# A change to a kernel

A Trainium2 kernel in Tile. Each change is traced through the code before it is run; then its result is given, and at the end why.

## The inputs

From the reference program:

~~~python
D_MODEL = 1024
BATCH = 1
SEQ = 512
DEPTH = 1
DN_HEADS = 4
DN_HEAD_DIM = 128
DN_WIDTH = DN_HEADS * DN_HEAD_DIM
DN_CONV = 5
DN_CHUNK = 64
N_DIR = 2
SWA_Q_HEADS = 8
SWA_KV_HEADS = 2
SWA_HEAD_DIM = 64
SWA_WIDTH = SWA_Q_HEADS * SWA_HEAD_DIM
SWA_KV_WIDTH = SWA_KV_HEADS * SWA_HEAD_DIM
WINDOW = 128
BLOCK = 128
ROPE_THETA = 10000.0
EPS = 1e-6
MIX_WIDTH = DN_WIDTH + SWA_WIDTH
SPLITS = (DN_WIDTH, DN_WIDTH, DN_WIDTH, DN_WIDTH, N_DIR * DN_HEADS, N_DIR * DN_HEADS,
          SWA_WIDTH, SWA_KV_WIDTH, SWA_KV_WIDTH, SWA_WIDTH)
IN_WIDTH = 4 * DN_WIDTH + 2 * N_DIR * DN_HEADS + 2 * SWA_WIDTH + 2 * SWA_KV_WIDTH
MIX_WIDTH_2 = D_MODEL
ATT_WIDTH = MIX_WIDTH_2 // 2
GMLP_WIDTH = MIX_WIDTH_2 - ATT_WIDTH
ATT_HEAD_DIM = 64
N_ATT_HEADS = ATT_WIDTH // ATT_HEAD_DIM
N_GMLP_GROUPS = 8
GMLP_GROUP_DIM = GMLP_WIDTH // N_GMLP_GROUPS
CHUNK = 128
Q_BLOCK = 128
D_FF = 2816
CONV_WIDTH = 3
Q_END = ATT_WIDTH
K_END = 2 * ATT_WIDTH
V_END = 3 * ATT_WIDTH
def setup_inputs(seed=0):
    out = dict(first_inputs(seed))
    for name, value in second_inputs(seed + 1).items():
        if name != "x":
            out[name + "_2"] = value
    return out
def setup_inputs(seed=0):
    import zlib
    import numpy as np
    out = dict(_drawn_inputs(seed))
    spreads = {}
    factors = {'norm_w': 3.627,
     'dn_out_norm_w': 5.81,
     'swa_q_norm_w': 8.0,
     'swa_k_norm_w': 8.0,
     'swa_sinks': 8.0,
     'norm_mix_g_2': 3.922,
     'gmlp_norm_g_2': 31.745,
     'norm_ffn_g_2': 13.064,
     'conv_b_2': 27.709,
     'norm_final_g_2': 21.596,
     'b_spatial_2': 4.2,
     'b_forget_2': 3.957}
    for name, (base, spread) in spreads.items():
        noise = np.random.default_rng([zlib.crc32(name.encode()), seed]).standard_normal(out[name].shape)
        drawn = base * np.exp(spread * noise) if base else spread * noise
        out[name] = __import__('jax').numpy.asarray(drawn.astype(out[name].dtype))
    for name, factor in factors.items():
        out[name] = (out[name] * factor).astype(out[name].dtype)
    return out
~~~

## The kernel

This version passes the check below. Parts that the changes do not touch are left out, as marked.

~~~python
from contextlib import ExitStack
import numpy as np
import concourse.bass as bass
import concourse.tile as tile
from concourse import mybir
F32 = mybir.dt.float32
F32R = mybir.dt.float32r
BF16 = mybir.dt.bfloat16
AF = mybir.ActivationFunctionType
ALU = mybir.AluOpType
AX = mybir.AxisListType.X
PSUM = bass.MemoryType.PSUM
EPS = 1e-6
NEG = 1e30
NT = 4
KD = 8
DN_H = 4
# ... lines 18 to 34 left out
        c[i, 768 + i] = 1.0
        c[32 + i, 768 + i] = 1.0
    return c
# ... lines 38 to 43 stand in the diff
        self.ends = {}
        self.psum = set()
        self.table = 0
        self.seen = {}
        self.marks = {}
# ... lines 49 to 52 left out
    def region(ap):
        dims = [list(d) for d in ap.ap]
        row = max(1, int(np.prod(ap.tensor.shape[1:])))
        p, lo = divmod(ap.offset, row)
        span = sum((n - 1) * abs(s) for s, n in dims[1:])
        return p, p + (dims[0][1] - 1) * max(1, dims[0][0] // row) + 1, lo, lo + span + 1
    def last(self, ap, writes):
        p, q, lo, hi = self.region(ap)
        t = 0.0
        for (w, a, b, c, d), end in self.seen.get(ap.tensor.name, {}).items():
            if end > t and a < q and p < b and c < hi and lo < d and (w or not writes):
# ... lines 64 to 85 left out
        self.marks[name] = self.when(*aps) if aps else 0.0
    def give(self, tag, *tiles):
        self.back.append((max([self.now] + [e for t in tiles for e in self.seen.get(t.tensor.name, {}).values()]), tag))
# ... lines 89 to 113 left out
        self.streams, self.name, self.engine = streams, name, engine
# ... lines 115 to 153 left out
class FeatureMajor:
# ... lines 155 to 158 left out
    def at(self, s, k):
# ... lines 160 to 164 left out
def build(tc, a, out, dbg=None):
    with ExitStack() as ctx:
        _build(ctx, tc, a, out, dbg or (lambda *_: None))
def _build(ctx, tc, a, out, dbg):
    nc = tc.nc
    const = ctx.enter_context(tc.tile_pool(name="const", bufs=1))
    big = ctx.enter_context(tc.tile_pool(name="big", bufs=1))
    wp = ctx.enter_context(tc.tile_pool(name="wp", bufs=1))
# ... lines 173 to 175 left out
    S = Streams()
    PE, A, V, G, SP = (Engine(S, n, e) for n, e in (("pe", nc.tensor), ("act", nc.scalar), ("dve", nc.vector),
                                                     ("pool", nc.gpsimd), ("dma", nc.sync)))
    act = A.activation
    def pick(n, *choice):
        return min(choice, key=lambda c: max(S.now, S.ends.get(c[0].name, 0.0)) + c[1] + c[2] * n)[0]
    def copy(o, i):
        e = pick(o.free_size(), (A, 170, 0.7), (V, 130, 1.04))
# ... lines 184 to 189 stand in the diff
        PE.matmul(o, lhsT, rhs, start=start, stop=stop)
    def transpose(o, i):
        k = i.shape[0]
        PE.transpose(o, i, ident[0:k, 0:k])
    def get(tag, name, shape, dtype=F32):
        yield tag, 1
        return take(tag, name, shape, dtype)
    def get_all(tag, names, shape, dtype=F32):
        yield tag, len(names)
        return [take(tag, n, shape, dtype) for n in names]
    def take(tag, name, shape, dtype):
        if tag in ("mm", "dn", "sc"):
# ... lines 202 to 204 left out
        if tag in ("quad", "slot"):
            return big.tile(list(shape), dtype, tag=tag, name=name, bufs=ROOMS[tag])
        return tp.tile(list(shape), dtype, tag=tag, name=name, bufs=ROOMS[tag])
# ... lines 208 to 214 stand in the diff
        else:
            copy(hi, src)
        (lo_engine or V).tensor_tensor(lo, src, hi.bitcast(F32), op=ALU.subtract)
    def rsqrt(o, i):
        G.tensor_tensor(o, i, bc(mhalf, (128, i.shape[-1])), op=ALU.pow)
    class Weights:
# ... lines 221 to 227 left out
        def add(self, name, src, cols, kt, engines=None):
            for g in range((kt + 1) // 2):
                self.jobs.append((name, g, src, cols, min(2, kt), (engines or "VVVV")[g % 4]))
        def load(self):
            name, g, src, cols, kk, eng = self.jobs.pop(0)
            n = sum(c for _, c in cols)
            t = wp.tile([128, kk, n], F32, tag="wr", name=f"{name}r{g}", bufs=self.RAW)
            at = 0
            for c0, c in cols:
                SP.dma_start(out=t[:, :, at:at + c],
                             in_=src[g * 256:g * 256 + 128 * kk, c0:c0 + c].rearrange("(k p) c -> p k c", p=128))
                at += c
            self.nraw += 1
            self.raw.append((name, g, t, [128, kk, n], eng))
        def cut(self):
# ... lines 243 to 251 stand in the diff
        def pump(self):
            while self.jobs and self.nraw < self.RAW:
                self.load()
# ... lines 255 to 269 left out
    def gemm_fm(p, name, c0, act_t, kt=8, last=False, tok=slice(0, 512)):
        for k in range(kt):
            w = W.take(name, k // 2)
            for i, (sw, sx) in enumerate(PRODUCTS):
                mm(p[:, tok], w[sw][:, k % 2, c0:c0 + 128], act_t.at(sx, k)[:, tok],
# ... lines 275 to 298 left out
    cf = const.tile([128, 800], F32, name="cf")
# ... lines 300 to 314 left out
    ident = cf[:, 0:128]
# ... lines 316 to 332 left out
    sink = vec("sink", a["swa_sinks"], 8)
# ... lines 334 to 354 left out
    for g_ in range(4):
# ... lines 356 to 378 left out
    def norm(t, src, wv, dst, mark, parts=None):
        yield S.last(src, True)
        xs = yield from get("slot", f"{mark}{t}_xs", [128, 1024])
        ss = tiny(1, f"{mark}{t}_ss")
# ... lines 383 to 387 left out
        r = tiny(1, f"{mark}{t}_r")
        rsqrt(r, ss)
        if parts is None:
# ... lines 391 to 395 left out
        yield from to_features(xs, t, dst, 0, 8)
        S.give("slot", xs)
        S.mark(f"{mark}{t}", dst.span(0, 0, 4, slice(t * 128, t * 128 + 128)), dst.span(1, 4, 4, slice(t * 128, t * 128 + 128)))
    def softplus(o, y, n, name):
        def t_(x):
            return tmp("spx", [128, n], f"{name}_{x}", 6)
        ay = t_("ay")
        V.scalar_tensor_tensor(out=ay, in0=y, scalar=-1.0, in1=y, op0=ALU.mult, op1=ALU.max)
        e = t_("e")
        act(e, ay, AF.Exp, scale=-1.0)
        d = t_("d")
        V.tensor_scalar(d, e, 2.0, None, op0=ALU.add)
        V.reciprocal(d, d)
# ... lines 409 to 414 left out
        for k in range(7, 0, -1):
            V.scalar_tensor_tensor(out=pl, in0=pl, scalar=1.0 / (2 * k + 1), in1=s2, op0=ALU.add, op1=ALU.mult)
        V.scalar_tensor_tensor(out=pl, in0=pl, scalar=1.0, in1=s, op0=ALU.add, op1=ALU.mult)
# ... lines 418 to 451 stand in the diff
            out_ = o[:, rows[0] * 128:256]
            if b == 0:
                mm(out_, w, e[k][:, c:c + n], start=True, stop=False)
            mm(out_[0:64], w[:, 0:64], e[nb + k][:, c:c + n], start=False, stop=False)
# ... lines 456 to 463 stand in the diff
        A.copy(o, p[0:64])
        V.tensor_tensor(o, o, p[64:128], op=ALU.add)
    xn = FeatureMajor()
    identb = const.tile([128, 128], BF16, name="identb")
# ... lines 468 to 474 stand in the diff
        for _ in range(2):
            q = yield from get("quad", f"xn{_}", [128, 2, 4, 512], F32R)
            xn.add(q, 4)
        for t in range(NT):
            S.start(1, norm(t, big_x[:, t, :], nw1, xn, "xn"))
        yield S.when(row)
        for j in range(2):
            c = slice(j * 512, (j + 1) * 512)
            p = yield from get("sc", f"nw1p{j}", [128, 512])
            mm(p, one, row[:, c], start=True, stop=True)
            V.tensor_copy(nw1[:, c], p)
            S.give("sc", p)
        S.give("slot", row)
        S.mark("nw1")
        yield "xn1"
        V.tensor_copy(identb, ident)
# ... lines 491 to 497 stand in the diff
        V.tensor_copy(c1, p)
        S.give("dn", p)
        yield "xn3"
        S.give("quad", big_x)
        S.give("slot", nw1)
    bd = const.tile([128, NT, 16], F32, name="bd")
    beta = const.tile([128, 32], F32, name="beta")
    gs = const.tile([128, 64], F32, name="gs")
    eg = const.tile([128, 64], F32, name="eg")
    gd = const.tile([128, 32], F32, name="gd")
    neg = const.tile([128, 32], F32, name="neg")
    gt = const.tile([64, 128], F32R, name="gt")
    big_t = {}
    def dhn(ap):
        return ap.rearrange("p (e n) -> p e n", n=4)
    def gates():
        yield "bd"
        y = const.tile([128, 32], F32, name="gy")
        V.tensor_tensor(dhn(y), bd[:, :, 8:16].rearrange("p n e -> p e n"),
                        bc(dtb.unsqueeze(2), (128, 8, 4)), op=ALU.add)
        be = const.tile([128, 32], F32, name="be")
        act(dhn(be), bd[:, :, 0:8].rearrange("p n e -> p e n"), AF.Exp, scale=-1.0)
        ea = const.tile([128, 8], F32, name="ea")
        act(ea, alog, AF.Exp)
        g = const.tile([128, 32], F32, name="g")
        softplus(g, y, 32, "spg")
        V.scalar_tensor_tensor(out=dhn(g), in0=dhn(g), scalar=-1.0, in1=bc(ea.unsqueeze(2), (128, 8, 4)),
                               op0=ALU.mult, op1=ALU.mult)
        V.tensor_scalar(beta, be, 1.0, None, op0=ALU.add)
        V.reciprocal(beta, beta)
        yield S.when(g)
        p = yield from get("dn", "pg", [128, 64])
# ... lines 530 to 532 left out
        V.tensor_copy(gs, p)
        S.give("dn", p)
        yield S.when(gs)
        p = yield from get("dn", "pgt", [32, 128])
        transpose(p, gs[:, 0:32])
        V.tensor_copy(gt[0:32, :], p)
        V.tensor_tensor(gt[32:64, :], p, gt[0:32, :].bitcast(F32), op=ALU.subtract)
        S.give("dn", p)
        dbg("gs", gs, (128, 64))
        big_t["at"] = at = yield from get("quad", "at", [128, 4, 2, 4, 128])
        yield S.when(gt)
        for h in range(DN_H):
            for d in range(2):
# ... lines 546 to 554 stand in the diff
            act(at[:, 2 * i:2 * i + 2], at[:, 2 * i:2 * i + 2], AF.Exp, scale=-1.0)
        S.mark("decay")
        act(eg, gs, AF.Exp)
        V.tensor_tensor(gd, gs[:, 32:64], gs[:, 0:32], op=ALU.subtract)
        act(gd, gd, AF.Exp)
        V.tensor_scalar(neg, eg[:, 0:32], -1.0, None, op0=ALU.mult)
    swkv, swo = [], []
    swq, swz, zt = [], [], []
    kqv = {}
    def conv(p, m, c):
        act(c, p, AF.Copy, scale=c1[:, 2 * 12 + m:2 * 12 + m + 1])
        u = yield from get("e", "tap", [128, 512])
        act(u[:, 2:512], p[:, 0:510], AF.Copy, scale=c1[:, m:m + 1])
        G.tensor_tensor(c[:, 2:512], c[:, 2:512], u[:, 2:512], op=ALU.add)
        S.give("e", u)
        for j in (1, 3, 4):
            d = j - 2
            lo, hi = max(0, -d), 512 - max(0, d)
            V.scalar_tensor_tensor(out=c[:, lo:hi], in0=p[:, lo + d:hi + d],
                                   scalar=c1[:, j * 12 + m:j * 12 + m + 1], in1=c[:, lo:hi],
# ... lines 575 to 579 left out
    def tokens_by_columns(name, dst, func):
        for m in range(2):
            for t in range(NT):
                p = yield from get("mm", f"{name}p{m}{t}", [128, 256])
                yield from gemm_tm(p, f"{name}{m}", t, xn, last=t == NT - 1)
# ... lines 585 to 598 left out
    def products_1():
        kv = yield from get("e", "swk", [128, NT, 128])
# ... lines 601 to 611 left out
        kq = yield from get("quad", "kq", [128, DN_H, 2, 512])
        kqv["kq"] = kq
        for part, c in (("k", 1), ("q", 0), ("v", 2)):
# ... lines 615 to 621 left out
            for h in range(DN_H):
                p = yield from get(("mm", "sc")[h % 2], f"pd{part}{h}", [128, 512])
                yield from gemm_fm(p, f"{part}{h // 2}", (h % 2) * 128, xn, last=h % 2 == 1)
                dst = kqv["v"][h // 2][:, h % 2, :] if part == "v" else kq[:, h, 1 - c, :]
# ... lines 626 to 641 left out
        for m in range(4):
            p = yield from get("mm", f"swzp{m}", [128, 512])
            yield from gemm_fm(p, f"swz{m // 2}", m % 2 * 128, xn, last=m % 2 == 1)
# ... lines 645 to 648 left out
        for _ in range(2):
            S.give("quad", xn.blocks[4 * _][0])
        S.start(9, products_2())
    dsc = const.tile([128, 2, 16], F32, name="dsc")
    ske = const.tile([128, 16], F32, name="ske")
    ssq = const.tile([128, 16], F32, name="ssq")
    def sums(src, o, name):
        sq = yield from get("e", f"{name}_sq", [128, 512])
        act(sq, src, AF.Square)
        yield S.when(sq)
        p = yield from get("dn", f"{name}_ss", [128, 4])
        for n in range(4):
            mm(p[:, n:n + 1], sq[:, n * 128:(n + 1) * 128], ones[:, 0:1], start=True, stop=True)
        S.give("e", sq)
        V.tensor_scalar(o, p, EPS, None, op0=ALU.add)
        S.give("dn", p)
    def dn_keys(h):
        yield f"k{h}"
        yield "decay"
        if "lt" not in big_t:
            big_t["lt"] = None
            big_t["lt"] = yield from get("quad", "lt", [128, 32, 128])
            S.mark("lt")
# ... lines 672 to 686 stand in the diff
                V.scalar_tensor_tensor(out=lt[:, m, :], in0=p[:, n, :], scalar=dsc[:, d, h * 4 + n:h * 4 + n + 1],
                                       in1=at[:, h, d, n, :], op0=ALU.mult, op1=ALU.mult)
        S.give("dn", p)
        S.mark(f"lt{h}", lt[:, h * 4:h * 4 + 4, :], lt[:, 16 + h * 4:20 + h * 4, :])
    def dn_queries(h):
        yield f"q{h}"
        yield f"lt{h}"
        at, kq = big_t["at"], kqv["kq"]
        yield from sums(kq[:, h, 1, :], ssq[:, h * 4:h * 4 + 4], f"sq{h}")
        p = yield from get("dn", f"pkq{h}", [128, 4, 128])
        for n in range(4):
            mm(p[:, n, :], kq[:, h, 0, n * 128:(n + 1) * 128], kq[:, h, 1, n * 128:(n + 1) * 128], start=True, stop=True)
        for d in range(2):
            V.tensor_tensor(at[:, h, d], at[:, h, d], p, op=ALU.mult)
            G.tensor_tensor(at[:, h, d], at[:, h, d], bc((triup, trilow)[d].unsqueeze(1), (128, 4, 128)), op=ALU.mult)
        S.give("dn", p)
        S.mark(f"at{h}", at[:, h])
    def dn_values(pr):
# ... lines 705 to 708 left out
        rk = tiny(8, f"rk{pr}")
        rsqrt(rk, ske[:, c])
        V.tensor_mul(rk, rk, ske[:, c])
        yield "merged"
        if "vk" not in big_t:
            big_t["vk"] = None
            big_t["vk"] = yield from get("quad", "vk", [128, 4, 8, 128])
# ... lines 716 to 765 left out
        V.transpose(out=ud.rearrange("p m i -> p i m"), in_=xi)
        V.transpose(out=xd.rearrange("p m c -> p c m"), in_=xi.rearrange("p i c -> p c i"))
# ... lines 768 to 791 left out
        V.transpose(out=xd.rearrange("p m c -> p (m c)"), in_=ud.rearrange("p m c -> p (m c)"))
# ... lines 793 to 874 left out
    def dn_chain(pr, tag):
# ... lines 876 to 878 left out
        kq, vr, kt, z, at = kqv["kq"], big_t["vr", pr], big_t["kt", pr], big_t["z"], big_t["at"]
# ... lines 880 to 885 left out
        for step in range(4):
# ... lines 887 to 894 left out
            if step:
# ... lines 896 to 908 left out
                for x, (i, d) in enumerate(chains):
                    n, j, c = job[x]
                    scale = eg[:, d * 16 + c:d * 16 + c + 1]
# ... lines 912 to 961 left out
    mix_d, mix_s = FeatureMajor(), FeatureMajor()
    def dn_gate():
        for pr in range(2):
            yield f"o{pr}"
        for t in (kqv["kq"], big_t["at"], big_t["z"], big_t["vk"]):
# ... lines 967 to 969 left out
        mix_d.add(q, 4)
        sc = {}
        for pr in range(2):
            o, c = big_t["o", pr], slice(pr * 8, pr * 8 + 8)
            ss = tiny(8, f"oss{pr}")
            for i in range(2):
                sq = yield from get("e", f"osq{pr}{i}", [128, 4, 128])
                act(sq, o[:, i * 4:i * 4 + 4, :], AF.Square)
                V.reduce_sum(ss[:, i * 4:i * 4 + 4], sq, axis=AX)
                S.give("e", sq)
            rq = tiny(8, f"rqo{pr}")
            rsqrt(rq, ssq[:, c])
            V.tensor_scalar(rq, rq, 128.0 ** -0.5, None, op0=ALU.mult)
            rq2 = tiny(8, f"rqq{pr}")
            V.tensor_mul(rq2, rq, rq)
            V.tensor_mul(ss, ss, rq2)
            V.tensor_scalar(ss, ss, 1.0 / 128, EPS, op0=ALU.mult, op1=ALU.add)
            rsqrt(rq2, ss)
            V.tensor_mul(rq, rq, rq2)
            sc[pr] = rq
        for t in range(NT):
# ... lines 991 to 999 stand in the diff
            yield from to_features(g_, t, mix_d, 0, 4)
            S.give("e", g_)
        S.mark("mixd", mix_d.span(0, 0, 4, slice(0, 512)), mix_d.span(1, 0, 4, slice(0, 512)))
        for t in (*zt, big_t["o", 0], big_t["o", 1]):
            S.give("slot", t)
    trig = cf[:, 512:768].rearrange("p (s n c) -> p s n c", s=2, n=4)
    rqs = const.tile([128, NT, 8], F32, name="rqs")
    nrqs = const.tile([128, NT, 8], F32, name="nrqs")
    sw = {}
    def rope_tables(wv, name):
        cw = yield from get("e", name, [128, 2, NT, 2, 32])
        for half in range(2):
            tt(cw[:, 0, :, half, :], trig[:, 0], bc(wv[:, half * 32:half * 32 + 32].unsqueeze(1), (128, NT, 32)), ALU.mult)
            tt(cw[:, 1, :, half, :], trig[:, 1], bc(wv[:, 32 - half * 32:64 - half * 32].unsqueeze(1), (128, NT, 32)),
               ALU.mult)
        return cw
    def rope(x, cw, u):
        shape = (128, x.shape[1], x.shape[2], 32)
        for half in range(2):
            tt(u[:, half], x[:, :, :, 32 - half * 32:64 - half * 32], bc(cw[:, 1, :, half].unsqueeze(2), shape), ALU.mult)
        tt(x, x, bc(cw[:, 0].rearrange("p n a c -> p n (a c)").unsqueeze(2), shape[:3] + (64,)), ALU.mult)
        for half in range(2):
            h = slice(half * 32, half * 32 + 32)
            tt(x[:, :, :, h], x[:, :, :, h], u[:, half], (ALU.subtract, ALU.add)[half])
    def swa_rotate():
# ... lines 1025 to 1029 left out
        ss = tiny(8, "swk_ss")
# ... lines 1031 to 1042 left out
        for n in range(NT):
# ... lines 1044 to 1046 left out
            ss = tiny(8, f"swq_ss{n}")
# ... lines 1048 to 1058 left out
    def swa_keys():
        yield "merged"
        yield "krot"
        kah = yield from get("slot", "kah", [128, 2, 512], F32R)
        kal = yield from get("slot", "kal", [64, 2, 512], F32R)
        sw["kah"], sw["kal"] = kah, kal
        for n in range(NT):
            kd = yield from get("e", f"sw_kd{n}", [128, 2, 2, 64])
            k = swkv[0][:, n, :].rearrange("p (h c) -> p h c", h=2)
            pick(256, (V, 70, 1.04), (G, 100, 2.2)).tensor_copy(kd, bc(k.unsqueeze(2), (128, 2, 2, 64)))
            yield S.when(kd)
            p = yield from get("sc", f"sw_kp{n}", [128, 2, 128])
# ... lines 1071 to 1074 left out
            copy(kah[:, :, tok], p)
            V.tensor_tensor(kal[:, :, tok], p[0:64], kah[0:64, :, tok].bitcast(F32), op=ALU.subtract)
            S.give("sc", p)
            yield 0
        S.give("e", swkv[0])
        S.mark("kah", kah, kal)
    def swa_queries():
        yield "kah"
        qs = yield from get("quad", "qs", [128, NT, 4, 2, 128], F32R)
        sw["qs"] = qs
        for n in range(NT):
            yield f"qrot{n}"
            p = yield from get("sc", f"sw_qp{n}", [128, 4, 128])
            for j in range(4):
                transpose(p[:, j, :], swq[n // 2][:, n % 2, j * 128:(j + 1) * 128])
            for e in range(2):
                half = p[64 * e:64 * e + 64]
                copy(qs[0:64, n, :, e, :], half)
                V.tensor_tensor(qs[64:128, n, :, e, :], half, qs[0:64, n, :, e, :].bitcast(F32), op=ALU.subtract)
            S.give("sc", p)
            S.mark(f"qs{n}", qs[:, n])
            if n % 2:
                S.give("slot", swq[n // 2])
# ... lines 1098 to 1137 stand in the diff
                S.start(3, swa_finish(n))
    def swa_finish(n):
        yield "swz"
        if n == 0:
            q = yield from get("quad", "mxs", [128, 2, 4, 512], F32R)
            mix_s.add(q, 4)
# ... lines 1144 to 1146 left out
        so = swo[0][:, :, tok]
        tt(so, so, swz[0][:, :, tok], ALU.mult)
        hi, lo = (mix_s.span(s, 0, 4, tok) for s in range(2))
        copy(hi, so)
        tt(lo, so, hi.bitcast(F32), ALU.subtract)
        S.mark(f"mixs{n}", hi, lo)
        if n == NT - 1:
            for t in (sw["kah"], sw["kal"], swkv[1]):
                S.give("slot", t)
            for t in (sw["qs"], swo[0]):
                S.give("quad", t)
    res = {}
    def add_part(name, qt, t, act_t, last, ss=None):
        p = yield from get("mm", f"{name}p{t}{qt}", [128, 256])
        yield from gemm_tm(p, f"{name}{qt}", t, act_t, 4, last)
        xs = res["x"][:, t, qt * 256:(qt + 1) * 256]
# ... lines 1163 to 1184 stand in the diff
            S.start(1, then(t, ss[:, t, :]))
    def products_2():
        res["x"] = yield from get("quad", "xr", [128, NT, 1024])
        for t in range(NT):
            SP.dma_start(out=res["x"][:, t, :], in_=a["x"][0, t * 128:(t + 1) * 128, :])
        nw2 = yield from get("slot", "nw2", [128, 1024])
        SP.dma_start(out=nw2, in_=a["norm_mix_g_2"][0:1, :].to_broadcast([128, 1024]))
        xn.blocks = []
# ... lines 1193 to 1199 stand in the diff
        yield "xm3"
        S.give("slot", nw2)
    ff = const.tile([128, 8, NT], F32, name="ff")
    c2 = const.tile([128, 176], F32, name="c2")
    vg, uu, vv, att = [], [], [], []
    mix_a, mix_g = FeatureMajor(), FeatureMajor()
    qkb = {}
    def conv_weights():
        r2 = tmp("ks", [128, 128], "r2", 5)[0:88]
        SP.dma_start(out=r2, in_=a["conv_w_2"][0, 0:2].rearrange("j (m p) -> (j m) p", p=128))
        r3 = tmp("ks", [128, 128], "r3", 5)[0:88]
# ... lines 1211 to 1213 left out
        p = yield from get("dn", "pc2", [128, 176])
# ... lines 1215 to 1217 left out
        S.give("dn", p)
    def products_3():
# ... lines 1220 to 1222 left out
        for m in range(2):
            for t in range(NT):
# ... lines 1225 to 1227 left out
                yield from gemm_tm(p, f"vg{m}", t, xn, last=t == NT - 1)
# ... lines 1229 to 1246 left out
        S.start(3, fa_attend_all(iter([(h, j) for h in range(8) for j in range(2)])))
        for g_ in range(4):
# ... lines 1249 to 1277 left out
    def fa_proj(g_):
        qk = yield from get("quad", f"qk{g_}", [128, 4, 2, 512], F32R)
        qa, ka, qb, kb = qk[:, 0], qk[:, 1], qk[0:68, 2], qk[0:68, 3]
        G.memset(qk[64:68, 2:4].bitcast(F32), 1.0)
        p = yield from get("mm", f"pq{g_}", [128, 512])
        yield from gemm_fm(p, f"qk{g_}", 0, xn)
        for hh in range(2):
            src = p[64 * hh:64 * hh + 64, :]
            act(qa[0:64, hh, :], src, AF.Copy, scale=0.125)
            V.scalar_tensor_tensor(out=qa[64:128, hh, :], in0=src, scalar=0.125, in1=qa[0:64, hh, :].bitcast(F32),
                                   op0=ALU.mult, op1=ALU.subtract)
        G.tensor_copy(qb[0:64], qa[0:64].bitcast(F32))
        S.give("mm", p)
        p = yield from get("mm", f"pk{g_}", [128, 512])
        yield from gemm_fm(p, f"qk{g_}", 128, xn, last=True)
        for hh in range(2):
            src = p[64 * hh:64 * hh + 64, :]
            A.copy(ka[0:64, hh, :], src)
            A.copy(ka[64:128, hh, :], src)
            V.tensor_tensor(kb[0:64, hh, :], src, ka[0:64, hh, :].bitcast(F32), op=ALU.subtract)
        S.give("mm", p)
        yield "cs"
        for hh in range(2):
            h = 2 * g_ + hh
            G.dma_start(out=qb[64:66, hh, :], in_=qkb["cs"][h:64:32, :])
            G.dma_start(out=kb[66:68, hh, :], in_=qkb["cs"][64 + h:128:32, :])
        if g_ == 3:
            S.give("e", qkb["cs"])
        qkb[g_] = (qa, ka, qb, kb)
        S.mark(f"qk{g_}", qk)
    fa_left = [4] * 4
# ... lines 1309 to 1315 stand in the diff
            g_, hh = divmod(h, 2)
            yield f"qk{g_}"
            qa, ka, qb, kb = qkb[g_]
            rows = slice(64 * hh, 64 * hh + 64)
            def score(i, p):
                n = 2 * j + i
                w_ = (n + 1) * 128
                tok = slice(n * 128, n * 128 + 128)
# ... lines 1324 to 1340 stand in the diff
                S.give("quad", qa)
                S.start(3, fa_finish(g_))
    def fa_finish(g_):
        if g_ == 0:
            q = yield from get("quad", "mxa", [128, 2, 4, 512], F32R)
            mix_a.add(q, 4)
            S.mark("mxa")
        yield "mxa"
        src = att[g_ // 2][:, g_ % 2, :]
        hi, lo = (mix_a.at(s, g_) for s in range(2))
        copy(hi, src)
        tt(lo, src, hi.bitcast(F32), ALU.subtract)
        S.mark(f"mixa{g_}", hi, lo)
    def spatial():
# ... lines 1355 to 1360 left out
        vss = const.tile([128, NT, 8], F32, name="vss")
        vsf = vss.rearrange("p n g -> p (n g)")
        for t in range(2):
            sq = qd[:, 2 + t]
            act(sq.rearrange("p a c -> p (a c)"), vg[t].rearrange("p a c -> p (a c)"), AF.Square)
            V.reduce_sum(vsf[:, t * 16:t * 16 + 16], sq.rearrange("p a (b c) -> p (a b) c", b=2), axis=AX)
        V.tensor_scalar(vsf, vsf, 1.0 / 64, EPS, op0=ALU.mult, op1=ALU.add)
# ... lines 1368 to 1383 left out
        for gg in range(8):
            p = yield from get("dn", f"psg{gg}", [128, 4, 64])
# ... lines 1386 to 1391 left out
            S.give("dn", p)
# ... lines 1393 to 1395 left out
        mix_g.add(q, 4)
        yield S.when(*uu)
        for t in range(NT):
            dbg(f"mixbs{t}", uu[t // 2][:, t % 2, :], (128, 512))
            yield from to_features(uu[t // 2][:, t % 2, :], t, mix_g, 0, 4)
        for t in (*vg, *uu):
            S.give("slot", t)
        S.mark("mixg", mix_g.span(0, 0, 4, slice(0, 512)), mix_g.span(1, 0, 4, slice(0, 512)))
    xd_ = [dram.tile([128, 1024], F32, name=f"xd{t}") for t in range(NT)]
    xf = FeatureMajor()
    def products_4():
        nw3 = yield from get("slot", "nw3", [128, 1024])
        SP.dma_start(out=nw3, in_=a["norm_ffn_g_2"][0:1, :].to_broadcast([128, 1024]))
        def then(t, parts):
# ... lines 1410 to 1416 stand in the diff
        yield "xf3"
        yield 0
        S.give("slot", nw3)
        for t in (mix_a.blocks[0][0], mix_g.blocks[0][0], res["x"]):
            S.give("quad", t)
    ffa = FeatureMajor()
    def conv3(p, m, c):
        act(c, p, AF.Identity, scale=c2[:, 88 + m:89 + m], bias=c2[:, 132 + m:133 + m])
# ... lines 1425 to 1428 left out
    def products_5():
        for m in range(FF_T):
# ... lines 1431 to 1436 left out
            pa = yield from get("mm", f"fa{m}", [128, 512])
            pg = yield from get("dn", f"fg{m}", [128, 512])
            halves = [slice(0, 512)] if m else [slice(0, 256), slice(256, 512)]
            for hi, tok in enumerate(halves):
                if m == 0:
                    yield f"xf{2 * hi}"
                    yield f"xf{2 * hi + 1}"
# ... lines 1444 to 1467 left out
    def products_6():
# ... lines 1469 to 1474 left out
        for half in range(2):
# ... lines 1476 to 1492 left out
            for t in range(NT):
# ... lines 1494 to 1500 left out
                junk = yield from get("e", f"fj{half}{t}", [128, 512])
                act(junk, xs, AF.Square, accum_out=fss[:, t, half:half + 1])
                S.give("e", junk)
                if half == 1:
                    ms = tiny(1, f"fms{t}")
                    V.tensor_tensor(ms, fss[:, t, 0:1], fss[:, t, 1:2], op=ALU.add)
                    V.tensor_scalar(ms, ms, 1.0 / 1024, EPS, op0=ALU.mult, op1=ALU.add)
                    r = tiny(1, f"fr{t}")
# ... lines 1509 to 1523 left out
    for pr in range(2):
        S.start(2, dn_chain(pr, ("dn", "sc")[pr]))
    S.start(3, dn_gate())
# ... lines 1527 to 1534 stand in the diff
_INS = [
    "x", "norm_w", "w_in", "dn_conv_w", "dn_a_log", "dn_dt_bias", "dn_out_norm_w", "swa_q_norm_w",
    "swa_k_norm_w", "swa_sinks", "w_out", "norm_mix_g_2", "w_in_2", "b_forget_2", "gmlp_norm_g_2",
# ... lines 1538 to 1540 left out
def kernel(**inputs):
# ... lines 1542 to 1545 left out
    for name in _INS:
        v = np.ascontiguousarray(inputs[name])
        arrays[f"in_{name}"] = v
        aps[name] = nc.dram_tensor(f"in_{name}", v.shape, mybir.dt.from_np(v.dtype), kind="ExternalInput").ap()
    arrays["in_cf"] = shape_constants()
    aps["cf"] = nc.dram_tensor("in_cf", (128, 800), F32, kind="ExternalInput").ap()
# ... lines 1552 to 1556 left out
~~~

## The check

Each version is built for the chip and then run in the instruction-level simulator with its race detector on. The run must end, and the outputs must be finite and agree with the reference within bounds. A version can fail by a data race, a semaphore race, a deadlock, NaN or inf, wrong values, a read of memory that it has not written, or a refusal by the build. The simulator fills memory that was never written with NaN and refuses most reads of bytes that still belong to an earlier tile. Tile gives a tile its slot at its first write; tiles of one tag take their slots in the order in which the code first writes them, while other ready work may be reordered; a deadlock over slots is found when the kernel is built. The race detector takes semaphore waits and drains, with what follows from them, as order. Queue order serves between TensorE's matmuls and transposes, except in the row-tile case below; on another engine it does not order a compute instruction's write after an earlier compute instruction's read, whatever the distance. It also counts as data races, when nothing orders them, two engines on one PSUM bank and 32-partition quadrant, reads included; two matmuls from different row tiles of one tiling mode into one bank and quadrant; and two Pool instructions in which different Q7 cores both read or both write the same 16 partitions, the cores being counted from each operand's start partition. A wait on an engine's compute instruction covers its earlier compute instructions. Most reads of SBUF or PSUM bytes last written under another tensor's name are refused, padding included.

## Change 1, to the kernel above

~~~diff
--- before.py
+++ after.py
@@ -38,6 +38,9 @@
 ROOMS = dict(quad=6, slot=10, mm=2, dn=2, sc=4, e=12)
 TABLES = {AF.Exp: 1, AF.Silu: 2, AF.Gelu_apprx_tanh: 3}
 SLACK = 1200
+WK = 4
+BIAS = 0
+BIAS2 = 0
 class Streams:
     def __init__(self):
         self.now = 0.0
@@ -184,6 +187,11 @@
         (e.copy if e is A else e.tensor_copy)(o, i)
     def tt(o, x, y, op):
         pick(o.free_size(), (V, 70, 1.04), (G, 100, 2.2)).tensor_tensor(o, x, y, op=op)
+    def scaled(o, x, factor):
+        if pick(o.free_size(), (V, 70, 0.52), (A, 170, 0.7)) is V:
+            V.tensor_scalar(o, x, factor, None, op0=ALU.mult)
+        else:
+            act(o, x, AF.Copy, scale=factor)
     def bc(ap, shape):
         return ap.to_broadcast(list(shape))
     def mm(o, lhsT, rhs, start, stop):
@@ -208,7 +216,7 @@
     def tmp(tag, shape, name, bufs, dtype=F32):
         return tp.tile(list(shape), dtype, tag=tag, name=name, bufs=bufs)
     def tiny(n, name):
-        return tmp(f"tg{n}", [128, n], name, {1: 16, 2: 4, 4: 8, 8: 16}[n])
+        return tmp(f"tg{n}", [128, n], name, {1: 16, 2: 24, 4: 8, 8: 16}[n])
     def split(hi, lo, src, lo_engine=None):
         if lo_engine is G:
             A.copy(hi, src)
@@ -243,9 +251,9 @@
             name, g, t, shape, eng = self.raw.pop(0)
             hi = wp.tile(shape, F32R, tag="wh", name=f"{name}h{g}", bufs=self.HI)
             lo = wp.tile(shape, F32R, tag="wl", name=f"{name}l{g}", bufs=self.HI)
-            e = pick(hi.free_size(), (A, 170, 0.7), (V, 70, 0.52))
+            e = pick(hi.free_size(), (A, 170, 0.7), (V, 70 + BIAS2, 0.52))
             (e.copy if e is A else e.tensor_copy)(hi, t)
-            tt(lo, t, hi.bitcast(F32), ALU.subtract)
+            pick(hi.free_size(), (V, 70 + BIAS, 1.04), (G, 100, 2.2)).tensor_tensor(lo, t, hi.bitcast(F32), op=ALU.subtract)
             self.nhi += 1
             self.nraw -= 1
             self.ready[name, g] = (hi, lo)
@@ -418,34 +426,39 @@
         m = t_("m")
         V.tensor_scalar(m, y, 0.0, None, op0=ALU.max)
         V.scalar_tensor_tensor(out=o, in0=pl, scalar=2.0, in1=m, op0=ALU.mult, op1=ALU.add)
-    def softmax_pair(name, nblk, score, numerators, weights, dst):
-        p = yield from get_all("sc", [f"{name}_s{i}" for i in range(2)], [128, 512])
-        e = yield from get_all("e", [f"{name}_e{i}" for i in range(2)], [128, 512])
+    def softmax_pair(name, nblk, score, numerators, normalise, weights, dst):
+        e = []
         for i in range(2):
-            score(i, p[i])
-        den = numerators(p, e)
-        for i in range(2):
-            w_ = nblk[i] * 128
-            V.tensor_scalar(e[i][:, 0:w_], e[i][:, 0:w_], den[i], None, op0=ALU.mult)
+            p = yield from get("sc", f"{name}_s{i}", [128, 512])
+            x = yield from get("e", f"{name}_e{i}", [128, 512])
+            e.append(x)
+            score(i, p)
+            numerators(i, p, x)
+            S.give("sc", p)
+        normalise(e)
         blocks, at = [], 0
         for b in range(nblk[1]):
             rows = [i for i in range(2) if b < nblk[i]]
             blocks.append((at % 512, len(rows) * 128, at // 512, rows))
             at += len(rows) * 128
+        nb = (at + 511) // 512
         yield S.when(*e)
+        p = yield from get_all("sc", [f"{name}_t{i}" for i in range(nb)], [128, 512])
         for b, (c, _, k, rows) in enumerate(blocks):
             for i in rows:
                 transpose(p[k][:, c:c + 128], e[i][:, b * 128:(b + 1) * 128])
                 c += 128
         for x in e:
             S.give("e", x)
-        nb = (at + 511) // 512
         e = yield from get_all("e", [f"{name}_{x}{i}" for x in "hl" for i in range(nb)], [128, 512], F32R)
         for k in range(nb):
             w_ = min(512, at - 512 * k)
             copy(e[k][:, 0:w_], p[k][:, 0:w_])
             V.tensor_tensor(e[nb + k][:, 0:w_], p[k][:, 0:w_], e[k][:, 0:w_].bitcast(F32), op=ALU.subtract)
-        o = p[1][:, 256:512] if at <= 768 else p[0][:, 0:256]
+        c = 256 if 0 < at % 512 <= 256 else 0
+        o = p.pop()[:, c:c + 256]
+        for x in p:
+            S.give("sc", x)
         yield S.when(*e)
         for b, (c, n, k, rows) in enumerate(blocks):
             w = weights(b)
@@ -456,8 +469,7 @@
             if b:
                 mm(out_, w, e[k][:, c:c + n], start=False, stop=b == nblk[1] - 1)
         dst(o)
-        for x in p:
-            S.give("sc", x)
+        S.give("sc", o)
         for x in e:
             S.give("e", x)
     def add_halves(o, p):
@@ -468,7 +480,6 @@
     maskl = const.tile([128, 128], BF16, name="maskl")
     maskr = const.tile([128, 128], BF16, name="maskr")
     sel = const.tile([64, 32], F32R, name="sel")
-    nsel = const.tile([64, 32], F32R, name="nsel")
     c1 = const.tile([128, 68], F32, name="c1")
     nsink = const.tile([128, 8], F32, name="nsink")
     def setup():
@@ -491,7 +502,6 @@
         V.tensor_scalar(maskl, triup, -1.0, NEG, op0=ALU.add, op1=ALU.mult)
         V.tensor_scalar(maskr, trilow, -1.0, NEG, op0=ALU.add, op1=ALU.mult)
         V.tensor_copy(sel, cf[0:64, 768:800])
-        V.tensor_scalar(nsel, cf[0:64, 768:800], -1.0, None, op0=ALU.mult)
         V.tensor_scalar(nsink, sink, -1.0, None, op0=ALU.mult)
         p = yield from get("dn", "pc1", [128, 68])
         transpose(p, r1[0:68, :])
@@ -546,9 +556,15 @@
                 p = yield from get("dn", f"pf{h}{d}", [128, 4, 128])
                 for n in range(4):
                     col = d * 16 + h * 4 + n
-                    mm(p[:, n, :], bc(sel[:, col:col + 1], (64, 128)), gt, start=True, stop=False)
-                    mm(p[:, n, :], gt, bc(nsel[:, col:col + 1], (64, 128)), start=False, stop=True)
-                act(at[:, h, d], p, AF.Abs)
+                    mm(p[:, n, :], bc(sel[:, col:col + 1], (64, 128)), gt, start=True, stop=True)
+                for n in range(4):
+                    col = d * 16 + h * 4 + n
+                    if pick(128, (A, 170, 0.7), (V, 200, 2.08)) is A:
+                        act(at[:, h, d, n], p[:, n, :], AF.Abs, bias=gs[:, col:col + 1], scale=-1.0)
+                    else:
+                        V.tensor_scalar(at[:, h, d, n], p[:, n, :], gs[:, col:col + 1], None, op0=ALU.subtract)
+                        V.scalar_tensor_tensor(out=at[:, h, d, n], in0=at[:, h, d, n], scalar=-1.0, in1=at[:, h, d, n],
+                                               op0=ALU.mult, op1=ALU.max)
                 S.give("dn", p)
                 yield 0
         for i in range(2):
@@ -672,15 +688,20 @@
         yield "lt"
         lt, at, kq = big_t["lt"], big_t["at"], kqv["kq"]
         c = slice(h * 4, h * 4 + 4)
-        yield from sums(kq[:, h, 0, :], ske[:, c], f"sk{h}")
+        p = yield from get("dn", f"pkk{h}", [128, 4, 128])
+        for n in range(4):
+            k = kq[:, h, 0, n * 128:(n + 1) * 128]
+            mm(p[:, n, :], k, k, start=True, stop=True)
+        junk = yield from get("e", f"kj{h}", [128, 4, 128])
+        for n in range(4):
+            V.scalar_tensor_tensor(out=junk[:, n, :], in0=p[:, n, :], scalar=1.0, in1=ident, op0=ALU.mult, op1=ALU.mult,
+                                   accum_out=ske[:, h * 4 + n:h * 4 + n + 1])
+        S.give("e", junk)
+        V.tensor_scalar(ske[:, c], ske[:, c], EPS, None, op0=ALU.add)
         r2 = tiny(4, f"rk2{h}")
         V.reciprocal(r2, ske[:, c])
         V.tensor_tensor(dsc[:, :, c], beta.rearrange("p (d m) -> p d m", d=2)[:, :, c],
                         bc(r2.unsqueeze(1), (128, 2, 4)), op=ALU.mult)
-        p = yield from get("dn", f"pkk{h}", [128, 4, 128])
-        for n in range(4):
-            k = kq[:, h, 0, n * 128:(n + 1) * 128]
-            mm(p[:, n, :], k, k, start=True, stop=True)
         for d in range(2):
             for n in range(4):
                 m = d * 16 + h * 4 + n
@@ -991,9 +1012,13 @@
             g_ = yield from get("e", f"gdn{t}", [128, 512])
             for h in range(DN_H):
                 j = (h % 2) * 4 + t
-                V.scalar_tensor_tensor(out=g_[:, h * 128:(h + 1) * 128], in0=big_t["o", h // 2][:, j, :],
-                                       scalar=sc[h // 2][:, j:j + 1],
-                                       in1=zt[t // 2][:, t % 2, h * 128:(h + 1) * 128], op0=ALU.mult, op1=ALU.mult)
+                o, f = big_t["o", h // 2][:, j, :], sc[h // 2][:, j:j + 1]
+                zh, gh = zt[t // 2][:, t % 2, h * 128:(h + 1) * 128], g_[:, h * 128:(h + 1) * 128]
+                if pick(128, (V, 70, 1.04), (A, 170, 0.7)) is V:
+                    V.scalar_tensor_tensor(out=gh, in0=o, scalar=f, in1=zh, op0=ALU.mult, op1=ALU.mult)
+                else:
+                    act(gh, o, AF.Copy, scale=f)
+                    tt(gh, gh, zh, ALU.mult)
             dbg(f"mixd0{t}", g_[:, 0:256], (128, 256))
             dbg(f"mixd1{t}", g_[:, 256:512], (128, 256))
             yield S.when(g_)
@@ -1098,40 +1123,40 @@
             yield 0
     left = [4] * NT
     def swa_worker(units):
-        for n, m in units:
+        for n, h in units:
             yield "kah"
             yield f"qs{n}"
             yield "swo"
             lo, hi = max(0, n - 1), min(NT, n + 2)
-            kv, nb = m // 2, hi - lo
+            kv, nb = h // 4, hi - lo
             kah, kal, qs = sw["kah"], sw["kal"], sw["qs"]
             def score(i, p):
                 keys = slice(lo * 128, hi * 128)
                 dst = p[:, 0:nb * 128]
-                mm(dst, qs[:, n, m, i, :], kah[:, kv, keys], start=True, stop=False)
-                mm(dst, qs[0:64, n, m, i, :], kal[:, kv, keys], start=False, stop=False)
+                mm(dst, qs[:, n, h // 2 + i, h % 2, :], kah[:, kv, keys], start=True, stop=False)
+                mm(dst, qs[0:64, n, h // 2 + i, h % 2, :], kal[:, kv, keys], start=False, stop=False)
                 if n > 0:
                     mm(p[:, 0:128], identb, maskl, start=False, stop=n == NT - 1)
                 if n < NT - 1:
                     mm(p[:, (nb - 1) * 128:nb * 128], identb, maskr, start=False, stop=True)
-            def numerators(p, e):
-                h = 2 * m
-                mx, nmx, den, es = (tiny(2, f"sw_{x}{n}{m}") for x in ("mx", "nm", "dn", "es"))
-                for i in range(2):
-                    V.reduce_max(mx[:, i:i + 1], p[i][:, 0:nb * 128], axis=AX)
-                    V.tensor_scalar(nmx[:, i:i + 1], mx[:, i:i + 1], nrqs[:, n, h + i:h + i + 1],
-                                    nsink[:, h + i:h + i + 1], op0=ALU.mult, op1=ALU.min)
-                    act(e[i][:, 0:nb * 128], p[i][:, 0:nb * 128], AF.Exp, bias=nmx[:, i:i + 1],
-                        scale=rqs[:, n, h + i:h + i + 1], accum_out=den[:, i:i + 1])
-                V.tensor_tensor(es, nmx, sink[:, h:h + 2], op=ALU.add)
+            mx, nmx, den, es = (tiny(2, f"sw_{x}{n}{h}") for x in ("mx", "nm", "dn", "es"))
+            def numerators(i, p, e):
+                V.reduce_max(mx[:, i:i + 1], p[:, 0:nb * 128], axis=AX)
+                V.tensor_scalar(nmx[:, i:i + 1], mx[:, i:i + 1], nrqs[:, n, h + 2 * i:h + 2 * i + 1],
+                                nsink[:, h + 2 * i:h + 2 * i + 1], op0=ALU.mult, op1=ALU.min)
+                act(e[:, 0:nb * 128], p[:, 0:nb * 128], AF.Exp, bias=nmx[:, i:i + 1],
+                    scale=rqs[:, n, h + 2 * i:h + 2 * i + 1], accum_out=den[:, i:i + 1])
+            def normalise(e):
+                V.tensor_tensor(es, nmx, sink[:, h:h + 3:2], op=ALU.add)
                 act(es, es, AF.Exp)
                 V.tensor_tensor(den, den, es, op=ALU.add)
                 V.reciprocal(den, den)
-                return [den[:, i:i + 1] for i in range(2)]
+                for i in range(2):
+                    scaled(e[i][:, 0:nb * 128], e[i][:, 0:nb * 128], den[:, i:i + 1])
             def dst(o):
-                for i in range(2):
-                    add_halves(swo[0][64 * i:64 * i + 64, m, n * 128:n * 128 + 128], o[:, i * 128:i * 128 + 128])
-            yield from softmax_pair(f"sw{n}{m}", (nb, nb), score, numerators,
+                add_halves(swo[0][64 * (h % 2):64 * (h % 2) + 64, h // 2:h // 2 + 2, n * 128:n * 128 + 128],
+                           o.rearrange("p (i c) -> p i c", i=2))
+            yield from softmax_pair(f"sw{n}{h}", (nb, nb), score, numerators, normalise,
                                     lambda b: swkv[1][:, lo + b, kv].rearrange("p a c -> p (a c)"), dst)
             left[n] -= 1
             if left[n] == 0:
@@ -1163,22 +1188,23 @@
         V.tensor_tensor(xs, xs, p, op=ALU.add)
         S.give("mm", p)
         if ss is not None:
-            junk = tmp("jk", [128, 256], f"{name}j{t}{qt}", 1)
+            junk = yield from get("e", f"{name}j{t}{qt}", [128, 256])
             act(junk, xs, AF.Square, accum_out=ss[:, t, qt:qt + 1])
+            S.give("e", junk)
     def out_proj(name, first, second, marks, normed, then):
         yield marks[0]
         for qt in range(4):
             for t in range(NT):
                 yield from add_part(f"{name}{first[0]}", qt, t, first[1], t == NT - 1)
         ss = const.tile([128, NT, 4], F32, name=f"{name}ss")
-        for m in marks[1]:
-            yield m
+        for t in range(NT):
+            for m in marks[1][t]:
+                yield m
+            for qt in range(2):
+                yield from add_part(f"{name}{second[0]}", qt, t, second[1], t == NT - 1, ss)
         for i in range(2):
             q = yield from get("quad", f"{name}n{i}", [128, 2, 4, 512], F32R)
             normed.add(q, 4)
-        for qt in range(2):
-            for t in range(NT):
-                yield from add_part(f"{name}{second[0]}", qt, t, second[1], t == NT - 1, ss)
         for t in range(NT):
             for qt in (2, 3):
                 yield from add_part(f"{name}{second[0]}", qt, t, second[1], t == NT - 1, ss)
@@ -1193,7 +1219,7 @@
         def then(t, parts):
             dbg(f"xb{t}", res["x"][:, t, :], (128, 1024))
             yield from norm(t, res["x"][:, t, :], nw2, xn, "xm", parts)
-        yield from out_proj("wo", ("d", mix_d), ("s", mix_s), ("mixd", [f"mixs{t}" for t in range(NT)]), xn, then)
+        yield from out_proj("wo", ("d", mix_d), ("s", mix_s), ("mixd", [[f"mixs{t}"] for t in range(NT)]), xn, then)
         for m in (mix_d, mix_s):
             S.give("quad", m.blocks[0][0])
         S.start(9, products_3())
@@ -1309,7 +1335,7 @@
     def fa_attend_all(units):
         yield "vv"
         yield from two(att, "att")
-        for _ in range(2):
+        for _ in range(WK):
             S.start(4, fa_worker(units))
     def fa_worker(units):
         for h, j in units:
@@ -1324,17 +1350,16 @@
                 mm(p[:, 0:w_], qa[:, hh, tok], ka[:, hh, 0:w_], start=True, stop=False)
                 mm(p[:, 0:w_], qb[:, hh, tok], kb[:, hh, 0:w_], start=False, stop=False)
                 mm(p[:, n * 128:w_], identb, maskr, start=False, stop=True)
-            def numerators(p, e):
-                nmx, den = (tiny(2, f"fa_{x}{h}{j}") for x in ("nm", "dn"))
-                for i in range(2):
-                    w_ = (2 * j + i + 1) * 128
-                    V.reduce_max(nmx[:, i:i + 1], p[i][:, 0:w_], axis=AX, negate=True)
-                    act(e[i][:, 0:w_], p[i][:, 0:w_], AF.Exp, bias=nmx[:, i:i + 1], accum_out=den[:, i:i + 1])
-                V.reciprocal(den, den)
-                return [den[:, i:i + 1] for i in range(2)]
+            nmx, den = (tiny(2, f"fa_{x}{h}{j}") for x in ("nm", "dn"))
+            def numerators(i, p, e):
+                w_ = (2 * j + i + 1) * 128
+                V.reduce_max(nmx[:, i:i + 1], p[:, 0:w_], axis=AX, negate=True)
+                act(e[:, 0:w_], p[:, 0:w_], AF.Exp, bias=nmx[:, i:i + 1], accum_out=den[:, i:i + 1])
+                V.reciprocal(den[:, i:i + 1], den[:, i:i + 1])
+                scaled(e[:, 0:w_], e[:, 0:w_], den[:, i:i + 1])
             def dst(o):
                 add_halves(att[g_ // 2][rows, g_ % 2, j * 256:j * 256 + 256], o)
-            yield from softmax_pair(f"fa{h}{j}", (2 * j + 1, 2 * j + 2), score, numerators,
+            yield from softmax_pair(f"fa{h}{j}", (2 * j + 1, 2 * j + 2), score, numerators, lambda e: None,
                                     lambda b: vv[b][:, h].rearrange("p a c -> p (a c)"), dst)
             fa_left[g_] -= 1
             if fa_left[g_] == 0:
@@ -1410,7 +1435,7 @@
             dbg(f"xc{t}", res["x"][:, t, :], (128, 1024))
             yield from norm(t, res["x"][:, t, :], nw3, xf, "xf", parts)
             SP.dma_start(out=xd_[t], in_=res["x"][:, t, :])
-        yield from out_proj("wp", ("g", mix_g), ("a", mix_a), ("mixg", [f"mixa{t}" for t in range(NT)]), xf, then)
+        yield from out_proj("wp", ("g", mix_g), ("a", mix_a), ("mixg", [[f"mixa{g_}" for g_ in range(4)]] * NT), xf, then)
         for t in (*att, *vv):
             S.give("slot", t)
         S.start(9, products_5())
@@ -1527,8 +1552,8 @@
     S.start(6, swa_rotate())
     S.start(6, swa_keys())
     S.start(6, swa_queries())
-    swa_units = iter([(n, m) for n in range(NT) for m in range(4)])
-    for _ in range(2):
+    swa_units = iter([(n, h) for n in range(NT) for h in (0, 1, 4, 5)])
+    for _ in range(WK):
         S.start(5, swa_worker(swa_units))
     S.start(9, products_1())
     S.run()
~~~

### Trace

1. Hunks in order.
 - New constants `WK = 4`, `BIAS = 0`, `BIAS2 = 0`.
 - `scaled`: a multiply on V or A, by `pick`.
 - `tiny(2)` goes from 4 to 24 buffers (tag `tg2`).
 - `cut`: biases of 0, and `tt` written out.
 - `softmax_pair`: one `sc` tile per score, then `nb` transpose tiles, and a new output column `c`.
 - `nsel` is removed.
 - Decay: one matmul per block, then Abs with a bias from `gs`, on A or V.
 - `dn_keys`: squared norms from the diagonal of `pkk`, with `junk` in `e`.
 - `dn_gate`: A or V per head.
 - `swa_worker`: units (n, h), heads h and h+2.
 - `add_part`: `junk` moves from `jk` to `e`. `out_proj`: marks per t, and the quads taken later.
 - `fa_worker`: per-score normalising. Both worker kinds go from 2 to 4.

2. Decay algebra. Before, `p[i,j]` was G[j] from `sel` times `gt`, plus -G[i] from `gt` times `nsel`. Now `p[i,j]` = G[j], and A computes |-G[j] + gs[i,col]|. `gt` is the transpose of `gs[:, 0:32]`, hi in rows 0:32 and lo in rows 32:64. The largest `col` is 16+12+3 = 31, so `gs[:, col]` is the same quantity, per partition. The V arm computes x = G[j] - G[i], then max(-x, x). Both arms agree with the old Abs. `nsel` has no reader left in the printed lines.

3. Can A and V meet in the bank of `pf`? The four columns of one `p` may go to different engines, reads included. Tile serialises pairs of engines on one bank within a tensor and generates the semaphores, and the Trainium skill's PSUM page makes bank by quadrant the unit to guard. The V arm's second op reads its first op's output in `at`, a tracked dependency. Closed.

4. `softmax_pair` columns by hand.
 - Sliding window, n=0: nb=2 blocks, at = 512, one tile, at % 512 = 0, so c = 0.
 - n=1: at = 768, two tiles, remainder 256, so c = 256 in tile 1. Its transposes fill 0:256.
 - fa j=0: blocks (1,2), at = 256+128 = 384, one tile, c = 0.
 - fa j=1: blocks (3,4), at = 3·256+128 = 896, two tiles, remainder 384, c = 0 in tile 1.
 
 With c = 0 the output overwrites transposed scores. Are those still needed? The loop `copy(e[k][:, 0:w_], ...)` and the `lo` subtract read every column first, and they precede the matmuls in the code, so Tile orders write after read. The first product `mm(out_, w, ..., start=True)` has rows[0] = 0 and covers all 256 columns, so nothing old is accumulated. Later products use start=False on set bits. Popping the last tile and giving the rest back leaves `o` owning its slot until `S.give("sc", o)`. `o` is a slice, and `give` uses `t.tensor.name`, as for `qa`.

5. Head pairing. h takes 0, 1, 4, 5, and i adds 2, giving {0,2}, {1,3}, {4,6}, {5,7}: each head once. `kv = h // 4` gives 0, 0, 1, 1, right for four query heads per kv head. Head h+2i lies at `qs[:, n, h // 2 + i, h % 2]`, because the query tile is split as pair j and half e. The destination is rows 64·(h%2) and blocks h//2 to h//2+1: for h=5, blocks 2 and 3 in rows 64:128, heads 5 and 7. `sink[:, h:h + 3:2]` at h=5 gives 5 and 7, within 8. Four units per n match `left = [4] * NT`. Shapes are [64,2,128] on both sides of `add_halves`.

6. `tg2` slots. A swa unit uses 4 tiles (mx, nm, dn, es), and 4 workers have at most 16 live; fa has 2·4 = 8. Could both run together? fa starts inside products_3, started after products_2 has waited for every `mixs`. Even the sum is 24. Growth is 20 small tiles, while `jk` (1 KiB) and `nsel` disappear.

7. Rooms `sc` 4 and `e` 12 under four workers. Can they hold and wait in a circle? A worker holds one `sc`, at times with one `e`, and wants one `e`; or holds one or two `e` and wants one or two `sc`; or holds one or two `sc` and wants two or four `e`. Worst case: two workers hold all four `sc` and want four `e` each, while the other two hold at most 4 `e`. That leaves 8, enough for one even with four held elsewhere. If all four hold one `sc` and one `e`, four more `e` are needed, 8 in all. Other `e` holders shown, among them rope tables, taps, `kd`, `cs` and `sq`, are mostly short-lived. `dn_chain(1, "sc")` also uses `sc`; its lines are left out. No cycle is shown.

8. `dn_keys` now holds a `dn` room while asking for `e`, and `sums` holds an `e` while asking for `dn`. A circle needs all 12 `e` gone. The printed holders do not show that. The instruction itself: `in0` in PSUM, `in1=ident` in SBUF, one PSUM tensor input, legal. Scalar 1.0 times the identity leaves the diagonal, and `accum_out` should sum to |k|². Whether the builder's accumulate sums with op1 = mult is not printed. If it reduced by product, ske would be 0 plus EPS and the values wrong. The skill mentions op forms that write out an accumulator, but does not say what this one reduces by. This is the residual risk. EPS is added afterwards, as in `sums`; each column of `ske` is written before `reciprocal`, and `dn_values` reads `ske` after that.

9. `out_proj`. The t-outer, qt-inner order for qt 0,1 holds two weight names at once, as the loop for (2, 3) does, and `last` on t = 3 frees both. Waiting for `mixs1` with weights held: `swa_finish` needs `swz`, marked in products_1, already past. For `wp`, all four `mixa` are waited at t=0. `normed.add` still precedes `S.start(1, then(...))`. All four `ss` columns are written before `then` is started.

10. `scaled` and `dn_gate`. `act(..., AF.Copy, scale=` a [128,1] AP`)` is the form `conv` has. `tt` on G sees only SBUF. fa: `den[:, i]` is written by its accumulate, then inverted, then used, per column; swa does so after both. `S.when(*e)` follows either.

11. Weighing. The algebra, columns, pairing and slot sums close. The riskiest new accesses are the output over transposed scores, closed by the earlier `copy`/subtract reads, and the accumulate in `dn_keys`, which rests on a sum. The next is a circle over rooms with unseen lines in `dn_chain`. The forecast is a pass.

Verdict before the run: it passes the check (chance of passing: 79 in 100).

### Result

The version passed the check.

## Why change 1 passed

A near version was refused by the build:

~~~text
AssertionError: tensor_tensor on nc.gpsimd: abs_max with in0 dt.float32, in1 dt.float32 and out dt.float32 has no Pool-engine datapath: with a floating-point out the Pool engine runs only pow, or add, subtract and mult on floating-point inputs (neuron-cc: NCC_IBIR766 "the Pool engine only supports pow/add/subtract/mult for float TensorTensor", or NCC_IXCG966 / NCC_IXCG083 when in0 is a 32- or 64-bit integer); use nc.vector.tensor_tensor
  line 1554, in _build: S.run()
  line 112, in run: s[2] = next(s[1])
  line 566, in gates: G.tensor_tensor(at[:, h, d, n], at[:, h, d, n], at[:, h, d, n], op=ALU.abs_max)
  line 155, in call: return emit(*args, **kw)
~~~

From that version to this one:

~~~diff
--- before.py
+++ after.py
@@ -560,9 +560,10 @@
                 for n in range(4):
                     col = d * 16 + h * 4 + n
-                    if pick(128, (A, 170, 0.7), (V, 130, 1.04)) is A:
+                    if pick(128, (A, 170, 0.7), (V, 200, 2.08)) is A:
                         act(at[:, h, d, n], p[:, n, :], AF.Abs, bias=gs[:, col:col + 1], scale=-1.0)
                     else:
                         V.tensor_scalar(at[:, h, d, n], p[:, n, :], gs[:, col:col + 1], None, op0=ALU.subtract)
-                        G.tensor_tensor(at[:, h, d, n], at[:, h, d, n], at[:, h, d, n], op=ALU.abs_max)
+                        V.scalar_tensor_tensor(out=at[:, h, d, n], in0=at[:, h, d, n], scalar=-1.0, in1=at[:, h, d, n],
+                                               op0=ALU.mult, op1=ALU.max)
                 S.give("dn", p)
                 yield 0
@@ -1012,7 +1013,11 @@
             for h in range(DN_H):
                 j = (h % 2) * 4 + t
-                pick(128, (V, 70, 1.04), (G, 100, 2.2)).scalar_tensor_tensor(
-                    out=g_[:, h * 128:(h + 1) * 128], in0=big_t["o", h // 2][:, j, :], scalar=sc[h // 2][:, j:j + 1],
-                    in1=zt[t // 2][:, t % 2, h * 128:(h + 1) * 128], op0=ALU.mult, op1=ALU.mult)
+                o, f = big_t["o", h // 2][:, j, :], sc[h // 2][:, j:j + 1]
+                zh, gh = zt[t // 2][:, t % 2, h * 128:(h + 1) * 128], g_[:, h * 128:(h + 1) * 128]
+                if pick(128, (V, 70, 1.04), (A, 170, 0.7)) is V:
+                    V.scalar_tensor_tensor(out=gh, in0=o, scalar=f, in1=zh, op0=ALU.mult, op1=ALU.mult)
+                else:
+                    act(gh, o, AF.Copy, scale=f)
+                    tt(gh, gh, zh, ALU.mult)
             dbg(f"mixd0{t}", g_[:, 0:256], (128, 256))
             dbg(f"mixd1{t}", g_[:, 256:512], (128, 256))
~~~

The place where the version could most easily have broken is the new absolute value in `gates`. Each block of `p` now goes either to `act(at[:, h, d, n], p[:, n, :], AF.Abs, bias=gs[:, col:col + 1], scale=-1.0)` or to a subtract followed by an absolute value on another engine.

The near version finished the second arm with `G.tensor_tensor(..., op=ALU.abs_max)`. The build refused it: with a floating-point output the Pool engine runs only pow, or add, subtract and mult on floating-point inputs. That rule comes from the message.

The passing version writes `V.scalar_tensor_tensor(out=at[:, h, d, n], in0=at[:, h, d, n], scalar=-1.0, in1=at[:, h, d, n], op0=ALU.mult, op1=ALU.max)`, that is max(-x, x) on the Vector engine. The value is the same |G[j] - G[i]|, and no Pool instruction is left in this arm.

The near version also offered `scalar_tensor_tensor` to G in `dn_gate`. The build stopped in `gates`, so that line's own result is not run. The passing version offers V, or a scaled copy on A followed by `tt` with mult, an operation that the message allows on Pool.

The reused transpose tile holds because `copy` and the `lo` subtract read `p[k]` before the products write `o`.

On a chip. No chip run of this version is shown, and a pass in the simulator leaves that open.

The trace in hindsight. The forecast was right. Steps 2 and 4 carry most of it: the algebra of both arms, and the reads before the reused columns. Step 2 never tested whether each arm's operation is legal on its engine, which is where the near version failed; step 10 says only "`tt` on G sees only SBUF".

Step 7's count for the workers holds: two workers that hold two `sc` each have returned their `e` tiles through `S.give("e", x)`, and the other two hold at most two `e` each, which leaves 8, or 4 with four held elsewhere. It names some of the other `e` holders without counting them, and that part rests on left-out lines, those of `dn_chain` among them.

The result settles step 8's doubt: the accumulator sums closely enough for the check. It also settles the room circle for this build.

To carry over. When a change moves elementwise work between engines, check each operation and dtype against what that engine runs, on every arm of a `pick`: `tensor_tensor` on the Pool engine has no floating-point `abs_max`.
